# A change to a kernel

A Trainium2 kernel in raw Bass. Each change is traced through the code before it is run; then its result is given, and at the end why.

## The inputs

From the reference program:

~~~python
D_MODEL = 2048
BATCH = 1
SEQ = 256
DEPTH = 1
GRID_W = 64
MIX_WIDTH = D_MODEL
CONV_WIDTH = MIX_WIDTH // 2
NA_HEADS = 16
NA_HEAD_DIM = (MIX_WIDTH - CONV_WIDTH) // NA_HEADS
NA_WIDTH = NA_HEADS * NA_HEAD_DIM
CONV_KERNEL = 31
WIN_ROWS_MAX = 8
WIN_COLS = 16
D_FF = 4 * D_MODEL
IN_COLS = 2 * CONV_WIDTH + 3 * NA_WIDTH
RMS_EPS = 1e-6
LN_EPS = 1e-5
NEG_INF = -1e30
MLA_HEADS = 16
Q_LORA = 512
KV_LORA = 512
QK_NOPE = 128
QK_ROPE = 64
V_HEAD = 128
QK_HEAD = QK_NOPE + QK_ROPE
ROPE_THETA = 10000.0
Q_BLOCK = 128
SGU_WIDTH = D_MODEL
SGU_GROUPS = 8
SGU_GROUP_DIM = SGU_WIDTH // SGU_GROUPS
CHUNK = 128
PEER_HEADS = 8
N_KEYS = 128
N_EXPERTS = N_KEYS * N_KEYS
PEER_TOPK = 16
KEY_DIM = 128
TOKEN_BLOCK = 128
EPS = 1e-6
OFF_CQ = Q_LORA
OFF_CKV = OFF_CQ + KV_LORA
OFF_KPE = OFF_CKV + QK_ROPE
OFF_SGU = OFF_KPE + 2 * SGU_WIDTH
IN_COLS_2 = OFF_SGU + 2 * D_MODEL
_drawn_inputs = setup_inputs
def setup_inputs(seed=0):
    out = dict(first_inputs(seed))
    for name, value in second_inputs(seed + 1).items():
        if name != "x":
            out[name + "_2"] = value
    return out
def setup_inputs(seed=0):
    import zlib
    import numpy as np
    out = dict(_drawn_inputs(seed))
    spreads = {}
    factors = {'b_dw': 3.148,
     'conv_ln_b': 4.581,
     'rpb': 6.706,
     'g_norm1_2': 2.685,
     'g_q_a_2': 8.0,
     'g_kv_a_2': 5.564,
     'sgu_ln_g_2': 5.312,
     'sgu_ln_b_2': 26.381,
     'b_spatial_2': 3.853,
     'b_gate_2': 22.818,
     'g_norm2_2': 8.0}
    for name, (base, spread) in spreads.items():
        noise = np.random.default_rng([zlib.crc32(name.encode()), seed]).standard_normal(out[name].shape)
        drawn = base * np.exp(spread * noise) if base else spread * noise
        out[name] = __import__('jax').numpy.asarray(drawn.astype(out[name].dtype))
    for name, factor in factors.items():
        out[name] = (out[name] * factor).astype(out[name].dtype)
    return out
~~~

## The kernel

This version passes the check below. Parts that the changes do not touch are left out, as marked.

~~~python
from contextlib import ExitStack
import concourse.bass as bass
import numpy as np
from concourse import mybir
F32 = mybir.dt.float32
F32R = mybir.dt.float32r
I32 = mybir.dt.int32
U32 = mybir.dt.uint32
U8 = mybir.dt.uint8
ACT = mybir.ActivationFunctionType
ALU = mybir.AluOpType
AX = mybir.AxisListType
P = 128
T = 256
NH = T // P
D = 2048
# ... lines 17 to 19 left out
TAPS = 31
PADT = T + TAPS - 1
HEADS, HD = 16, 64
GRID_W, WR, WC = 64, 8, 16
# ... lines 24 to 27 left out
QK = NOPE + ROPE
LC = LORA // P
GROUPS, GD = 8, 256
PH, NKEYS, TOPK = 8, 128, 16
PICKS = PH * TOPK
# ... lines 33 to 36 left out
C_ID, C_NA, C_CAUSAL, C_TRIL, C_FREQ, C_IOTA = 0, 128, 384, 512, 640, 672
# ... lines 38 to 57 left out
    half = ROPE // 2
# ... lines 59 to 73 left out
class Core:
# ... lines 75 to 83 left out
        self.at = (nc.sbuf_base + 31) // 32 * 32
# ... lines 85 to 94 left out
        self.ps = ctx.enter_context(nc.psum_tensor("ps", [P, 8, 512], F32))
# ... lines 96 to 104 left out
        at = self.at if at is None else self.arena + at
        size = 4 * int(np.prod(shape[1:]))
        self.at = at + (size + 31) // 32 * 32
        return self.nc.alloc_sbuf_tensor_at(name, shape, dt, offset=at)
    def scratch(self, at, *buffers):
        self.at = self.arena + at
# ... lines 111 to 113 left out
    def new(self, *names):
        self.stage += 1
        sems = [self.nc.alloc_semaphore(f"{n}_{self.stage}") for n in names]
        self.past += sems
        return sems
# ... lines 119 to 131 left out
    def load_slab(self, sp, dma, tile, i, first=False):
# ... lines 133 to 173 left out
    for half in range(NH):
# ... lines 175 to 201 left out
def dense(core, name, n, source, evacuate, nexts, w=512, dve_slab=None, before=None,
          act_tile=None, dve_tile=None, act_slab=None, pool_part=None, after_slab=None, pe_slab=None, block=None, p0=0):
    nc, base, outs = core.nc, core.tiles, core.outs
    split = core.ahead
    core.ahead = 1 if nexts is not None else 0
# ... lines 207 to 310 left out
def rms_factor(nc, dve, step, ms, out, tmp, width, eps, mean_ready, rooted, k):
    nc.vector.tensor_scalar(ms, ms, 1.0 / width, eps, ALU.mult, ALU.add).then_inc(mean_ready, 1)
    dve.wait_ge(rooted, k)
# ... lines 314 to 318 left out
def newton_root(nc, step, ms, out, tmp):
    step(nc.vector.reciprocal(out, tmp))
    step(nc.vector.tensor_tensor(tmp, out, out, ALU.mult))
    step(nc.vector.tensor_tensor(tmp, tmp, ms, ALU.mult))
    step(nc.vector.tensor_scalar(tmp, tmp, -0.5, 1.5, ALU.mult, ALU.add))
    step(nc.vector.tensor_tensor(out, out, tmp, ALU.mult))
class Branch:
    pass
def residual_tile_stage(core, block, branch, eps, gain_name, junk, nexts=None, evacuate=None, next_w=512):
    nc, base, outs, x = core.nc, core.tiles, core.outs, core.x
    core.ahead = 1
    ms, rf, tmp, parts, parts_x = (core.small[:, a:b] for a, b in ((0, 2), (2, 4), (4, 6), (16, 24), (24, 32)))
    steps, mean_ready, rooted, x_ready, x_turned, x_high, x_low, x_sums = core.new(
# ... lines 332 to 383 left out
    def _(act):
        def high(q):
            for c in range(4 * q, 4 * q + 4):
                act.wait_ge(x_turned, c + 5)
                nc.scalar.activation(core.th[:, c, :], bank(c), ACT.Copy, scale=gain(c)).then_inc(x_high, 1)
        def high_first(half):
            o = slice(half * P, (half + 1) * P)
            for c in range(4):
                act.wait_ge(x_turned, 4 * half + c + 1)
                nc.scalar.activation(core.th[:, c, o], bank(c)[:, o], ACT.Copy, scale=gain(c)).then_inc(x_high, 1)
        def root(half):
            act.wait_ge(mean_ready, half + 1)
            nc.scalar.activation(tmp[:, half:half + 1], ms[:, half:half + 1], ACT.Sqrt).then_inc(rooted, 1)
        def squares(q):
            act.wait_ge(x_ready, 2 * q + 2)
            for half in range(NH):
                if q:
                    act.wait_ge(x_sums, 2 * q - 1 + half)
                nc.scalar.activation(junk[:, half, :], x[:, half, cols(q)], ACT.Square,
                                     accum_out=parts_x[:, 4 * half + q:4 * half + q + 1]).then_inc(x_sums, 1)
# ... lines 404 to 421 left out
        act.wait_ge(mean_ready, 3)
        nc.scalar.activation(tmp, ms, ACT.Sqrt).then_inc(rooted, 1)
# ... lines 424 to 429 left out
    def _(dve):
        step = Steps(dve, steps)
        def mean(sums):
            step(nc.vector.tensor_reduce(ms, sums.rearrange("p (h q) -> p h q", h=NH), AX.X, ALU.add))
            nc.vector.tensor_scalar(ms, ms, 1.0 / D, eps, ALU.mult, ALU.add).then_inc(mean_ready, 1)
        def branch_mean(half):
            dve.wait_ge(branch.squared, half + 1)
            mine = ms[:, half:half + 1]
            step(nc.vector.tensor_reduce(mine, parts[:, 4 * half:4 * half + 4], AX.X, ALU.add))
            nc.vector.tensor_scalar(mine, mine, 1.0 / D, eps, ALU.mult, ALU.add).then_inc(mean_ready, 1)
        def branch_factor(half):
            dve.wait_ge(rooted, half + 1)
            newton_root(nc, step, *(z[:, half:half + 1] for z in (ms, rf, tmp)))
        def add(q, halves=range(NH)):
# ... lines 444 to 485 left out
        dve.wait_ge(rooted, 3)
# ... lines 487 to 489 left out
def mlp_stage(core, block, w_up, w_down, gain_row, gains, total, gained, nexts, scratch, junk):
# ... lines 491 to 494 left out
    NT = D // 512
    done, core.ahead, LAST = RING + core.ahead, 1, QUARTERS - 1
# ... lines 497 to 500 left out
    with ExitStack() as local:
        core.local = local
        cleared, squared, turned, f_high, f_low, gains_in, added, summed, scaled = core.new(
# ... lines 504 to 509 left out
        def _(sp):
            sp.dma_start(gains[:], gain_row.partition_broadcast(P)).then_inc(gains_in, 16)
# ... lines 512 to 552 left out
        def _(act):
            def read_out(q, n):
                tile = q * (2 * NT) + (base + n)
                act.wait_ge(core.slabs_used, tile * RING + (RING + 2))
                for half in range(NH):
                    nc.scalar.activation(relu[:, n % 2, half, :], core.ps[:, 2 * (n % 2) + half, :],
                                         ACT.Relu, scale=core.factor[:, half:half + 1]).then_inc(core.outs_free, 1)
# ... lines 560 to 564 left out
            def square(n):
                act.wait_ge(core.outs_free, (LAST * (2 * NT) + outs + NT + n) * 2 + 6)
                for half in range(NH):
                    if n:
                        act.wait_ge(summed, 2 * n - 1 + half)
                    nc.scalar.activation(junk[:, half, :], total[:, half, n * 512:(n + 1) * 512], ACT.Square,
                                         accum_out=parts[:, 4 * half + n:4 * half + n + 1]).then_inc(summed, 1)
# ... lines 572 to 598 left out
        def _(dve):
# ... lines 600 to 612 left out
            def scale(n):
                dve.wait_ge(core.outs_free, (LAST * (2 * NT) + outs + NT + n) * 2 + 6)
                for half in range(NH):
                    c = slice(n * 512, (n + 1) * 512)
                    nc.vector.tensor_tensor(gained[:, half, c], total[:, half, c], gains[:, c], ALU.mult).then_inc(scaled, 1)
# ... lines 618 to 644 left out
    def last_square(act, half):
        act.wait_ge(last_read, half + 1)
        act.wait_ge(summed, 2 * NT - 2)
        nc.scalar.activation(junk[:, half, :], total[:, half, end], ACT.Square,
                             accum_out=parts[:, 4 * half + NT - 1:4 * half + NT]).then_inc(last_squared, 1)
# ... lines 650 to 658 left out
    def gain(dve, half):
# ... lines 660 to 662 left out
        nc.vector.tensor_tensor(gained[:, half, end], total[:, half, end], gains[:, end], ALU.mult).then_inc(scaled, 1)
# ... lines 664 to 672 left out
    half, r = row // (P // GRID_W), row % (P // GRID_W)
# ... lines 674 to 693 left out
        at = (0 if t < 4 else 2 * CW) + t % 4 * T
# ... lines 695 to 698 left out
def mixing_stage(core, block, ins, nexts, b):
    nc, base, outs, x = core.nc, core.tiles, core.outs, core.x
    w_in, w_out, rpb, gain_row = (ins[n][0] for n in ("w_in", "w_out", "rpb", "post_mix_g"))
    core.ahead = 1
    const_in, rows_in, taps_in, x_in, rows_turned, rows_copied, taps_turned, taps_copied = core.new(
        "const_in", "rows_in", "taps_in", "x_in", "rows_turned", "rows_copied", "taps_turned", "taps_copied")
    x_turned, x_high, x_low, x_sums, mean_ready, x_rooted, factored = core.new(
        "x_turned", "x_high", "x_low", "x_sums", "mean_ready", "x_rooted", "factor_steps")
    ms, tmp, x_parts = core.small[:, 0:2], core.small[:, 4:6], core.small[:, 24:32]
    scale, side = HD ** -0.5, (TAPS - 1) // 2
# ... lines 709 to 711 left out
    (mean, centred, squared, var, var_in, rooted, normed, sig, affine, silu, c_high, c_low, stat_steps) = core.new(
        "mean", "centred", "squared", "var", "var_in", "rooted", "normed", "sigmoid", "affine", "silu_ready", "conv_high",
        "conv_low", "stat_steps")
# ... lines 715 to 717 left out
    gains_in, summed, scaled = core.new("gain_rows_in", "squares_summed", "branch_scaled")
# ... lines 719 to 747 left out
    def _(sp):
# ... lines 749 to 758 left out
        for s in range(RING, MIX_SLABS):
# ... lines 760 to 764 left out
            if s == IN_SLABS + RING:
                sp.wait_ge(silu, 2)
                sp.dma_start(b.gains[:], gain_row.partition_broadcast(P)).then_inc(gains_in, 16)
# ... lines 768 to 770 left out
    def _(pool):
        nc.gpsimd.memset(b.ut[:, :, 0:side], 0.0).then_inc(pads, 1)
        nc.gpsimd.memset(b.ut[:, :, side + T:], 0.0).then_inc(pads, 1)
# ... lines 774 to 778 left out
        for odd in range(2):
            o = slice((1 - odd) * HD, (2 - odd) * HD)
            mine = core.const[o, C_ID + (1 - odd) * GRID_W:C_ID + (2 - odd) * GRID_W]
# ... lines 782 to 918 left out
    def _(act):
        def x_high_part(q):
            act.wait_ge(rows_copied, 1)
            for c in range(4 * q, 4 * q + 4):
                act.wait_ge(x_turned, c + 1)
                nc.scalar.activation(core.th[:, c, :], x_bank(c), ACT.Copy, scale=x_gain(c)).then_inc(x_high, 1)
        def x_squares(q):
            for half in range(NH):
# ... lines 927 to 929 left out
                nc.scalar.activation(b.x_squares[:, n % 2, :], x[:, half, q * 512:(q + 1) * 512], ACT.Square,
                                     accum_out=x_parts[:, 4 * half + q:4 * half + q + 1]).then_inc(x_sums, 1)
# ... lines 932 to 939 left out
        def read_out(t):
# ... lines 941 to 943 left out
            for half in range(NH):
                f = core.factor[:, half:half + 1]
                if t < 4:
                    if t >= 2:
                        act.wait_ge(gated_turned, t - 1)
                    nc.scalar.activation(b.raw[:, t % 2, half, T:], bank(t, half)[:, T:], ACT.Sigmoid,
                                         scale=f).then_inc(gates_ready, 1)
                elif t < 8:
# ... lines 952 to 955 left out
                    nc.scalar.activation(b.raw[:, t % 2, half, :], bank(t, half), ACT.Copy, scale=f).then_inc(core.outs_free, 1)
                else:
                    nc.scalar.activation(b.v[:, half, (t - 8) * 512:(t - 7) * 512], bank(t, half), ACT.Copy,
                                         scale=f).then_inc(core.outs_free, 1)
# ... lines 960 to 970 left out
        def lay_heads(u):
# ... lines 972 to 974 left out
            for odd in range(2):
                o = slice(odd * HD, (odd + 1) * HD)
                nc.scalar.activation(b.qk[o, u % 2, odd, 0], core.ps[o, 4, 0:T], ACT.Copy, scale=scale).then_inc(qk_laid, 1)
# ... lines 978 to 981 left out
        def exponents(h):
            for half in range(NH):
                act.wait_ge(masked, NH * h + half + 1)
                nc.scalar.activation(b.s[:, h % 2, half, :], b.s[:, h % 2, half, :], ACT.Exp,
                                     bias=b.peak[:, h % 2, half:half + 1], scale=-1.0,
                                     accum_out=b.total[:, h, half:half + 1]).then_inc(exps, 1)
        def even(h):
            act.wait_ge(inverted, h + 1)
            for half in range(NH):
                nc.scalar.activation(b.s[:, h % 2, half, :], b.s[:, h % 2, half, :], ACT.Copy,
                                     scale=b.inverse[:, h, half:half + 1]).then_inc(evened_act, 1)
        def squares_of_conv():
            for g in range(2):
                act.wait_ge(centred, g + 1)
                nc.scalar.activation(chunks(b.sq, g), chunks(b.xc, g), ACT.Square).then_inc(squared, 1)
        def sigmoids():
            for c in range(CC):
                act.wait_ge(normed, c // 4 + 1)
# ... lines 1000 to 1007 left out
        def square(t, half):
            if t > IN_TILES or half == 0:
                act.wait_ge(summed, t - IN_TILES)
            n = 4 * half + t - IN_TILES
            return nc.scalar.activation(b.junk[:, half, :], bank(t, half), ACT.Square, accum_out=parts[:, n:n + 1])
        def sums(t):
# ... lines 1014 to 1016 left out
            square(t, 1).then_inc(summed, 1)
            act.wait_ge(scaled, t - IN_TILES + 1)
            square(t, 0).then_inc(core.outs_free, 1)
        for s in range(MIX_SLABS):
# ... lines 1021 to 1029 left out
            if s == RING:
                x_squares(2)
                x_squares(3)
                act.wait_ge(mean_ready, 1)
                nc.scalar.activation(tmp, ms, ACT.Sqrt).then_inc(x_rooted, 1)
# ... lines 1035 to 1046 left out
            if s == laid_at[-1] + 4:
                act.wait_ge(var_in, 1)
                nc.scalar.activation(ROOT, VAR, ACT.Sqrt).then_inc(rooted, 1)
# ... lines 1050 to 1065 left out
    def _(dve):
# ... lines 1067 to 1077 left out
        def x_factor():
# ... lines 1079 to 1081 left out
            nc.vector.tensor_scalar(ms, ms, 1.0 / D, 1e-6, ALU.mult, ALU.add).then_inc(mean_ready, 1)
# ... lines 1083 to 1103 left out
        def mask_and_peak(h):
# ... lines 1105 to 1110 left out
            for half in range(NH):
                o = b.s[:, h % 2, half].rearrange("p (r k) -> p r k", k=GRID_W)
                i = core.ps[:, 5, half * T:(half + 1) * T].rearrange("p (r k) -> p r k", k=GRID_W)
                nc.vector.tensor_tensor_reduce(out=o, in0=i, in1=head_biases(h, half), scale=-1.0, scalar=3e38, op0=ALU.add,
                                               op1=ALU.min, accum_out=b.peak[:, h % 2, half:half + 1]).then_inc(masked, 1)
# ... lines 1116 to 1131 left out
        def deviation():
            step = Steps(dve, stat_steps)
            dve.wait_ge(rooted, 1)
# ... lines 1135 to 1139 left out
        def norm():
            r = MEAN.unsqueeze(1).broadcast_to([P, 4, T])
            for g in range(2):
                tt(chunks(b.xc, g), chunks(b.xc, g), r, ALU.mult).then_inc(normed, 1)
        def scale_conv():
            for c in range(CC):
                dve.wait_ge(normed, c // 4 + 1)
# ... lines 1147 to 1160 left out
        def branch_scale(t):
# ... lines 1162 to 1164 left out
            tt(b.mix[:, 0, cols(t)], bank(t, 0), b.gains[:, cols(t)], ALU.mult).then_inc(scaled, 1)
            dve.wait_ge(summed, t - IN_TILES + 1)
            tt(b.mix[:, 1, cols(t)], bank(t, 1), b.gains[:, cols(t)], ALU.mult).then_inc(core.outs_free, 1)
# ... lines 1168 to 1207 left out
    def last_square(act, half):
# ... lines 1209 to 1214 left out
        nc.scalar.activation(b.junk[:, half, :], bank(LAST_TILE, half), ACT.Square,
                             accum_out=parts[:, n:n + 1]).then_inc(last_squared, 1)
# ... lines 1217 to 1238 left out
def latent_hooks(core, lat, ch, cl, kr, cos, sin, positions, junk, few):
# ... lines 1240 to 1255 left out
    ms, rf, tmp = core.small[:, 0:4], core.small[:, 4:8], core.small[:, 8:12]
# ... lines 1257 to 1264 left out
    def by_scalar(act, slab):
        if slab < 2:
            act.wait_ge(core.outs_free, outs * 2 + 4)
            for j in (2 * slab, 2 * slab + 1):
                nc.scalar.activation(squares[:, j, :], latent(j), ACT.Square, accum_out=ms[:, j:j + 1]).then_inc(sums, 1)
        if slab == 2:
            act.wait_ge(mean_ready, 1)
            nc.scalar.activation(tmp, ms, ACT.Sqrt).then_inc(rooted, 1)
        if 7 <= slab < 11:
            for c in (2 * slab - 14, 2 * slab - 13):
                act.wait_ge(turned, c + 1)
                nc.scalar.activation(ch[:, c, :], bank(c), ACT.Copy, scale=core.v("g_q_a_2", c)).then_inc(high, 1)
# ... lines 1277 to 1283 left out
    def by_vector(dve, slab, step=[]):
# ... lines 1285 to 1287 left out
        if slab == 2:
            dve.wait_ge(sums, 4)
            rms_factor(nc, dve, step, ms, rf, tmp, LORA, 1e-6, mean_ready, rooted, 1)
        if slab == 3:
            for j in range(4):
                nc.vector.tensor_scalar(latent(j), latent(j), rf[:, j:j + 1], None, ALU.mult).then_inc(scaled, 1)
# ... lines 1294 to 1353 left out
    split, core.ahead = core.ahead, 1
# ... lines 1355 to 1411 left out
def sgu_hooks(core, u, v, w, g_rows, b_rows, w_in, g_in, b_in, scratch):
    nc = core.nc
    outs = core.outs
    (turned, w_ready, sums, sums_dve, centred, mean_ready, rooted, done, scaled, normed, mixed, read) = core.new(
        "turned", "w_ready", "sums_by_act", "sums_by_dve", "centred", "mean_ready", "rooted", "dve_done",
        "scaled", "normed", "mixed", "read")
    wt, junk = core.scratch(scratch, ("w_spatial_t", [P, GROUPS, P]), ("junk", [P, D]))
    mean, ms, rf, tmp = (core.small[:, k:k + 2] for k in (12, 14, 16, 18))
# ... lines 1420 to 1422 left out
    def by_tensor(pe, slab):
# ... lines 1424 to 1428 left out
        if slab in (6, 7, 10, 11):
            first = {6: 0, 7: 2, 10: 4, 11: 6}[slab]
            for g in (first, first + 1):
                pe.wait_ge(normed, g + 1)
# ... lines 1433 to 1440 left out
    def by_scalar(act, slab):
        if slab == 0:
            act.wait_ge(core.outs_free, outs * 2 + 4)
            nc.scalar.activation(junk[:], v[:, 0, :], ACT.Identity, accum_out=mean[:, 0:1]).then_inc(sums, 1)
        if slab in (2, 3):
            act.wait_ge(sums, slab - 1)
            act.wait_ge(centred, slab - 1)
            nc.scalar.activation(junk[:], v[:, slab - 2, :], ACT.Square, accum_out=ms[:, slab - 2:slab - 1]).then_inc(sums, 1)
        if slab == 4:
            act.wait_ge(mean_ready, 1)
            nc.scalar.activation(tmp, ms, ACT.Sqrt).then_inc(rooted, 1)
# ... lines 1452 to 1454 left out
        for half in range(NH):
# ... lines 1456 to 1459 left out
    def by_vector(dve, slab, step=[]):
# ... lines 1461 to 1463 left out
        if slab == 0:
            dve.wait_ge(core.outs_free, outs * 2 + 4)
            nc.vector.tensor_reduce(mean[:, 1:2], v[:, 1, :], AX.X, ALU.add).then_inc(sums_dve, 1)
        if slab == 1:
            dve.wait_ge(sums, 1)
            dve.wait_ge(sums_dve, 1)
# ... lines 1470 to 1478 left out
        if slab == 4:
            dve.wait_ge(sums, 3)
# ... lines 1481 to 1483 left out
        if 5 <= slab < 9:
# ... lines 1485 to 1489 left out
            for g in (2 * slab - 10, 2 * slab - 9):
                dve.wait_ge(scaled, 2 * g + 2)
                o = v[:, :, columns(g)]
                nc.vector.tensor_tensor(o, o, b_rows[:, columns(g)].unsqueeze(1).broadcast_to([P, NH, GD]),
                                        ALU.add).then_inc(normed, 1)
# ... lines 1495 to 1499 left out
def gates_and_heads_stage(core, block, source, b_gate, q, kv, kr, rotated, masks, ob, nexts, scratch, few, z_th, z_tl):
    nc, base, outs = core.nc, core.tiles, core.outs
    split, core.ahead = core.ahead, 1
# ... lines 1503 to 1505 left out
    scale = QK ** -0.5
    width = 3 * P
    spans = ((0, P), (P, T))
    with ExitStack() as local:
        core.local = local
# ... lines 1511 to 1520 left out
        after = Named()
        after.z_low = z_low
# ... lines 1523 to 1555 left out
        def merge_of(dve, t):
            dve.wait_ge(opened, t + 1)
            c = t % tiles
            mine = ob[:, :, c * 512:(c + 1) * 512]
            if t < tiles:
                nc.vector.tensor_tensor(mine, mine, g[:], ALU.mult).then_inc(scaled, 1)
            else:
                dve.wait_ge(normed, 2 * HEADS)
# ... lines 1564 to 1568 left out
                nc.vector.tensor_tensor(mine, mine, g[:], ALU.add).then_inc(merged, 1)
        after.read_out_last = lambda dve: read_out_of(dve, n - 1)
        after.merge_last = lambda dve: merge_of(dve, n - 1)
        after.turn, after.high, after.low = turn_merged, high_merged, low_merged
# ... lines 1573 to 1593 left out
        def _(pe):
            mm = nc.tensor.matmul
            def weigh_values(h):
                pe.wait_ge(probs_copied, h + 1)
                pe.wait_ge(normed, 2 * h)
# ... lines 1599 to 1644 left out
        def _(act):
            def step(k):
# ... lines 1647 to 1653 left out
                if 0 <= h < HEADS:
                    act.wait_ge(peaked, h + 1)
                    for half, (at, m) in enumerate(spans):
                        nc.scalar.activation(s[:, at:at + m], s[:, at:at + m], ACT.Exp, bias=peak[:, half:half + 1],
                                             accum_out=total[:, h, half:half + 1]).then_inc(exps, 1)
                h = k - 3
                if 0 <= h < HEADS:
                    act.wait_ge(inverted, h + 1)
                    act.wait_ge(qr_copied, min(k + 1, HEADS))
                    for half in range(NH):
                        nc.scalar.activation(key(h, half), core.ps[:, 7, half * VH:(half + 1) * VH], ACT.Copy,
                                             scale=inverse[:, h, half:half + 1]).then_inc(normed, 1)
# ... lines 1666 to 1676 left out
        after.open_last = lambda act: open_gates_of(act, n - 1)
# ... lines 1678 to 1718 left out
    half, h, v = u // PH, u % PH, core.nc.vector
# ... lines 1720 to 1738 left out
def experts_of_pairs(core, dve, step, u, sub, b):
# ... lines 1740 to 1747 left out
    step.all(v.scalar_tensor_tensor(out=b.expert_f[:], in0=b.keys_of[:, 0, where], scalar=float(NKEYS),
# ... lines 1749 to 1763 left out
def out_and_queries_stage(core, block, w_out, w_queries, gain_rows, keys_in_dram, x_home, peer_u, p, z, z_th, z_tl):
    nc, base, outs = core.nc, core.tiles, core.outs
    split, core.ahead = core.ahead, 0
    x, W = core.x, 512
    ms, tmp, parts = core.small[:, 0:2], core.small[:, 4:6], core.small[:, 16:24]
# ... lines 1769 to 1772 left out
    with ExitStack() as local:
        core.local = local
        (gains_in, keys_in, x_kept, x_turned, x_high, x_low, x_sums, mean_ready, rooted, factored, keys_turned,
         keys_copied, scored, scores_out, h2_ready, steps) = core.new(
            "gains_in", "keys_in", "x_kept", "x_turned", "x_high", "x_low", "x_sums", "mean_ready", "rooted",
            "factor_steps", "keys_turned", "keys_copied", "scored", "scores_out", "h2_ready", "pick_steps")
        p.x_kept, p.h2_ready = x_kept, h2_ready
        p.picked, = core.new("unit_picked")
        p.landed = core.new(*[f"row_landed{i}" for i in range(GR)])
        p.scores_out = scores_out
        def cols(q):
            return slice(q * W, (q + 1) * W)
# ... lines 1785 to 1787 left out
        def _(sp):
            for t in range(1, 8):
                for i in range(RING):
                    core.load_slab(sp, source(t), base + t, i)
                if t == 4:
                    sp.wait_ge(core.slabs_used, (base + 4) * RING + 2)
                    sp.dma_start(p.gains[:], gain_rows.partition_broadcast(P)).then_inc(gains_in, 16)
# ... lines 1795 to 1864 left out
        def _(act):
            def high(q):
                for c in range(4 * q, 4 * q + 4):
                    act.wait_ge(x_turned, c + 1)
                    nc.scalar.activation(p.th[:, c, :], bank(c), ACT.Copy, scale=gain(c)).then_inc(x_high, 1)
            def squares(q):
                act.wait_ge(core.outs_free, (q + outs) * 2 + 6)
                for half in range(NH):
                    n = NH * q + half
                    nc.scalar.activation(p.squares[:, n % 2, :], x[:, half, cols(q)], ACT.Square,
                                         accum_out=parts[:, 4 * half + q:4 * half + q + 1]).then_inc(x_sums, 1)
# ... lines 1876 to 1889 left out
            def copy_scores(t):
                act.wait_ge(factored, 6)
                for half in range(NH):
                    act.wait_ge(scored, 2 * t + half + 1)
                    nc.scalar.activation(p.sub[:, half, 4 * t:4 * t + 4, :],
                                         core.ps[:, 4 + half, :].rearrange("p (j n) -> p j n", j=4), ACT.Copy,
                                         scale=core.factor[:, half:half + 1]).then_inc(scores_out, 1)
            for s in range(8 * RING):
# ... lines 1898 to 1912 left out
                if s == 20:
                    act.wait_ge(mean_ready, 1)
                    nc.scalar.activation(tmp, ms, ACT.Sqrt).then_inc(rooted, 1)
# ... lines 1916 to 1932 left out
        def _(dve):
# ... lines 1934 to 1944 left out
            def norm_h2(half):
                dve.wait_ge(gains_in, 16)
                nc.vector.scalar_tensor_tensor(out=p.h2[:, half, :], in0=x[:, half, :],
                                               scalar=core.factor[:, half:half + 1], in1=p.gains[:],
# ... lines 1949 to 1953 left out
            for s in range(8 * RING):
# ... lines 1955 to 1968 left out
                if s == 19:
                    dve.wait_ge(x_sums, 2 * 4)
                    step(nc.vector.tensor_reduce(ms, parts.rearrange("p (h q) -> p h q", h=NH), AX.X, ALU.add))
                    nc.vector.tensor_scalar(ms, ms, 1.0 / D, 1e-6, ALU.mult, ALU.add).then_inc(mean_ready, 1)
                if s == 20:
                    dve.wait_ge(rooted, 1)
                    newton_root(nc, step, ms, core.factor, tmp)
# ... lines 1976 to 1983 left out
def peer_stage(core, block, p, peer_u, peer_v, counts, gain, out):
    nc = core.nc
    UNITS, KB, SLOTS, HALF = NH * PH, 1024, 6, D // 2
    PIECE, WHOLE, SPLIT = 896, 640, 512
    SUMMED = WHOLE + SPLIT
    PARTS = ((0, WHOLE // 2), (WHOLE // 2, WHOLE // 2), (WHOLE, SPLIT))
    X_ADDED_BEFORE = 3 * NKEYS // 4
    v_rows = peer_v.rearrange("(a b) d -> a b d", a=NKEYS)
    v_pieces = peer_v.rearrange("e (c n) -> (e c) n", c=2)
    with ExitStack() as local:
        core.local = local
        (done, freed, shifted, exped, gelued, weighted, turned, columns, rows_hot, rows_one, hot_used, distant, read,
         iota_in, sums_in, x_back, gain_in, sums, mean_ready, rooted, normed, stored, final, piece_used,
         pieces_indexed, slab_used, quarters_turned, quarters_laid, rows_dotted) = core.new(
            "dve_done", "rows_used", "shifted", "exponentiated", "gelued", "weighted", "picks_turned",
            "columns_copied", "rows_hot", "rows_one", "hot_used", "distant", "spread_read", "iota_in",
            "sums_in", "x_back", "gain_in", "x_sums", "mean_ready", "rooted", "normed",
# ... lines 2001 to 2006 stand in the diff
        landed, rows = p.landed, p.rows
        place = core.place
        h2_turned = place("h2_turned", [P, DC, P], at=0)
        row_turned = place("row_turned", [P, DC, P], at=8 * KB)
        by_expert = place("by_expert", [P, NKEYS, P], at=-48 * KB)
        by_token = place("by_token", [P, P, NKEYS], at=16 * KB)
        apart_first = place("apart_first", [P, 32, 2, NKEYS], U8, at=40 * KB)
        apart_last = place("apart_last", [P, 16, 2, NKEYS], U8, at=48 * KB)
        apart_rest = place("apart_rest", [P, 80, 2, NKEYS], U8, at=52 * KB)
        junk = place("junk", [P, 2, D], at=16 * KB)
        row_hot = place("row_hot", [P, 8, NKEYS], at=80 * KB)
        col_hot = place("col_hot", [P, 8, NKEYS], at=84 * KB)
# ... lines 2019 to 2021 left out
        summed = place("x_and_pieces", [P, NH, PIECE], at=-85 * KB)
        pieces = place("expert_pieces", [P, GR, PIECE], at=-78 * KB)
        w_split = place("weights_high_low", [P, 2, 2, NH, P], F32R, at=80 * KB)
        v_split = place("slab_high_low", [P, 2, 2, SPLIT], F32R, at=84 * KB)
        piece_at = (core.const[:, C_TRIL:C_TRIL + PICKS].bitcast(U32), place("piece_index", [P, PICKS], U32, at=92 * KB)[:])
        piece_f = (core.const[:, C_TRIL:C_TRIL + PICKS], place("piece_number", [P, PICKS], at=92 * KB)[:])
        gains = place("g_final_rows", [P, D], at=-32 * KB)
        result = place("result", [P, NH, D], at=-24 * KB)
        iota = core.const[:, C_NA:C_NA + NKEYS]
        weight = core.const[:, C_NA + NKEYS:C_NA + NKEYS + NH * PICKS]
        left = place("x_summed", [P, NH, SUMMED], at=-48 * KB)
        ms, rf, tmp, sums_of = core.small[:, 0:2], core.small[:, 2:4], core.small[:, 4:6], core.small[:, 16:24]
        rows_out = out.rearrange("(h p) d -> p h d", p=P)
        def half_of(half):
            return slice(half * PICKS, (half + 1) * PICKS)
# ... lines 2037 to 2051 left out
        def _(sp):
            sp.dma_start(iota, counts).then_inc(iota_in, 16)
            for m in range(SLOTS):
                sp.wait_ge(freed, NH * PICKS + (4 * SUMMED * (m + 1) - 1) // (4 * D) + 1)
                sp.dma_start(slabs[:, m], v_rows[:, m, PIECE:D]).then_inc(slab_in[m], 16)
            sp.wait_ge(freed, NH * PICKS + 5)
            sp.wait_ge(p.x_kept, 16)
            sp.dma_start(summed[:], rows_out[:, :, 0:PIECE]).then_inc(sums_in, 16)
            for m in range(SLOTS, NKEYS):
                sp.wait_ge(slab_used, m - SLOTS + 1)
                sp.dma_start(slabs[:, m % SLOTS], v_rows[:, m, PIECE:D]).then_inc(slab_in[m % SLOTS], 16)
                if m == NKEYS // 2:
# ... lines 2064 to 2071 stand in the diff
        def _(pool):
            for n in range(GR, UNITS * TOPK):
                if n % TOPK == 0:
                    pool.wait_ge(p.picked, n // TOPK + 1)
                pool.wait_ge(*row_read(n - GR))
                gather_row(nc, p, n, peer_u)
            pool.wait_ge(freed, NH * PICKS + GR)
            pool.wait_ge(pieces_indexed, NH)
            for n in range(UNITS * TOPK):
                if n >= GR:
                    pool.wait_ge(piece_used, n - GR + 1)
# ... lines 2083 to 2087 left out
        def _(dve):
            step, final_step = Steps(dve, done), Steps(dve, final)
# ... lines 2090 to 2095 left out
            def share(half):
                dve.wait_ge(exped, half + 1)
                step(nc.vector.tensor_reduce(p.total[:], tops(half), AX.X, ALU.add))
# ... lines 2099 to 2104 left out
            def weighted_rows(at):
                dve.wait_ge(hot_used, P + at + 4)
                t = token_of(at)
                nc.vector.scalar_tensor_tensor(out=row_hot[:, at % 8:at % 8 + 4, :], in0=apart(t, 4, 0), scalar=0.0,
                                               in1=turned_w[:, t:t + 4].unsqueeze(2).broadcast_to([P, 4, NKEYS]),
                                               op0=ALU.is_equal, op1=ALU.mult).then_inc(rows_hot, 4)
            def index_pieces():
                step.all(*[nc.vector.scalar_tensor_tensor(out=piece_f[half], in0=p.keys_of[:, 0, half_of(half)], scalar=float(NKEYS),
# ... lines 2113 to 2122 left out
            def dot(n):
# ... lines 2124 to 2127 left out
                nc.vector.tensor_tensor_reduce(out=junk[:, k % 2, :], in0=rows[:, n % GR, :], in1=p.h2[:, n // PICKS, :],
                                               scale=1.0, scalar=0.0, op0=ALU.mult, op1=ALU.add,
                                               accum_out=weight[:, n:n + 1]).then_inc(freed, 1)
            def diagonal(n):
# ... lines 2132 to 2134 left out
                nc.vector.tensor_tensor_reduce(out=junk[:, k % 2, 0:P], in0=core.ps[:, (7, 5)[i % 2], 0:P],
                                               in1=core.ident, scale=1.0, scalar=0.0, op0=ALU.mult, op1=ALU.add,
                                               accum_out=weight[:, n:n + 1]).then_inc(freed, 1)
# ... lines 2138 to 2158 left out
            def add_piece(n):
                dve.wait_ge(piece_landed[n % GR], n // GR * 16 + 16)
                if n >= NH:
                    dve.wait_ge(piece_used, n - NH + 1)
                half, c = n % NH, n % NH * PICKS + n // NH
                nc.vector.scalar_tensor_tensor(out=summed[:, half, :], in0=pieces[:, n % GR, :], scalar=weight[:, c:c + 1],
                                               in1=summed[:, half, :], op0=ALU.mult, op1=ALU.add).then_inc(piece_used, 1)
# ... lines 2166 to 2175 left out
                    nc.vector.tensor_tensor(w_split[:, m % 2, 1, half, :], experts_of(half, m),
                                            w_split[:, m % 2, 0, half, :].bitcast(F32), ALU.subtract).then_inc(split_low, 1)
                dve.wait_ge(split_high, 3 * m + 3)
                nc.vector.tensor_tensor(v_split[:, m % 2, 1, :], slabs[:, m % SLOTS, WHOLE:],
                                        v_split[:, m % 2, 0, :].bitcast(F32), ALU.subtract).then_inc(split_low, 1)
            added = P // 8
            for m in range(NKEYS):
                low_parts(m)
                upto = P // 8 + (NH * PICKS - P // 8) * (m + 1) // NKEYS
                for n in range(added, upto):
                    add_piece(n)
# ... lines 2187 to 2202 stand in the diff
            def turn(half):
                pe.wait_ge(p.picked, (half + 1) * PH)
                if half:
                    pe.wait_ge(columns, 2)
                for n in range(2):
                    last = nc.tensor.transpose(core.ps[:, 6, n * P:(n + 1) * P], p.keys_of[:, n, half_of(half)], core.ident)
                last.then_inc(turned, 1)
                pe.wait_ge(weighted, half + 1)
                nc.tensor.transpose(core.ps[:, 6, 2 * P:3 * P], weight[:, half_of(half)], core.ident).then_inc(turned, 1)
            def spread(g, half, i):
                n = half * P + i
# ... lines 2214 to 2219 left out
            def slab(m):
                pe.wait_ge(slab_in[m % SLOTS], m // SLOTS * 16 + 16)
                first, end = m == 0, m == NKEYS - 1
                for half in range(NH):
                    for q, (at, n) in enumerate(PARTS[:2]):
# ... lines 2225 to 2228 left out
                for half in range(NH):
# ... lines 2230 to 2234 left out
                    if half == NH - 1 or end:
                        last.then_inc(slab_used, 1)
            def add_x():
                pe.wait_ge(x_back, 16)
                for half in range(NH):
                    for q, (at, n) in enumerate(PARTS):
# ... lines 2241 to 2263 left out
            for i, n in enumerate(PE_ROWS):
# ... lines 2265 to 2274 left out
            for m in range(NKEYS):
# ... lines 2276 to 2279 left out
        def _(act):
            def hot_by_scalar(count, t, at):
                act.wait_ge(hot_used, t + (at + 4))
                for w in range(2):
                    for i in range(4):
                        n = at + i
                        nc.scalar.activation((row_hot, col_hot)[w][:, n % 8, :], iota, ACT.Abs, scale=-1.0,
                                             bias=turned_keys[:, w, bass.ds(t + n, 1)]).then_inc(distant, 1)
                act.wait_ge(distant, count)
                for w in range(2):
                    hot = (row_hot, col_hot)[w][:, at % 8:at % 8 + 4, :]
                    nc.scalar.activation(hot, hot, ACT.Relu, scale=-1.0, bias=1.0).then_inc(
                        (rows_one, cols_hot[at % 8 // 4])[w], 4)
                act.wait_ge(rows_one, t + (at + 4))
                for i in range(4):
                    n = at + i
                    nc.scalar.activation(row_hot[:, n % 8, :], row_hot[:, n % 8, :], ACT.Copy,
                                         scale=turned_w[:, bass.ds(t + n, 1)]).then_inc(rows_hot, 1)
# ... lines 2298 to 2301 left out
            def measure_distances():
                for at in range(P):
                    t = token_of(at)
                    for w in range(2):
                        nc.scalar.activation(apart(t, 1, w), iota, ACT.Abs, scale=-1.0,
                                             bias=turned_keys[:, w, t:t + 1]).then_inc(distances_made, 1)
            def hot_columns(at):
# ... lines 2309 to 2311 left out
                nc.scalar.activation(col_hot[:, at % 8:at % 8 + 4, :], apart(token_of(at), 4, 1), ACT.Relu, scale=-1.0,
                                     bias=1.0).then_inc(cols_hot[at % 8 // 4], 4)
            def read_tokens(at):
                act.wait_ge(hot_used, P + at + 12)
                if at == 0:
                    act.wait_ge(freed, NH * PICKS + GR)
# ... lines 2318 to 2320 left out
            def exponentiate(half):
                act.wait_ge(shifted, half + 1)
                mine = p.top[:, half * PH:(half + 1) * PH, :]
                nc.scalar.activation(mine, mine, ACT.Exp).then_inc(exped, 1)
            def gelu(half):
                act.wait_ge(freed, (half + 1) * PICKS + GR)
                mine = weight[:, half_of(half)]
                nc.scalar.activation(mine, mine, ACT.Gelu_apprx_tanh).then_inc(gelued, 1)
# ... lines 2329 to 2342 left out
            for i, n in enumerate(PE_ROWS):
# ... lines 2344 to 2369 left out
            for at in range(0, P, 4):
                read_tokens(at)
                if at + 8 < P:
                    hot_columns(at + 8)
            act.wait_ge(read, 2 + 2 * P // 4)
            for m in range(NKEYS):
                act.wait_ge(slab_in[m % SLOTS], m // SLOTS * 16 + 16)
                if m >= 2:
                    act.wait_ge(slab_used, m - 1)
                for half in range(NH):
                    nc.scalar.copy(w_split[:, m % 2, 0, half, :], experts_of(half, m)).then_inc(split_high, 1)
# ... lines 2381 to 2397 stand in the diff
        KB = 1024
        place = core.place
        w_in, w_out, w_up, w_down = (ins[n][0] for n in ("w_in", "w_out", "w_up", "w_down"))
        w_in2, w_out2 = ins["w_in_2"][0], ins["w_out_2"][0]
        w_peer_q = ins["w_peer_q_2"][0].rearrange("d h k -> d (h k)")
        m = Named()
        m.raw = place("raw_pairs", [P, 2, NH, 512], at=0)
        m.raw_sq = place("sigmoids", [P, CC, T], at=0)
        m.conv = place("conv", [P, CC, T], at=8192)
        m.ut = place("gated_turned", [P, CC, PADT], at=16384)
        m.xc = place("centred", [P, CC, T], at=16384)
# ... lines 2409 to 2420 left out
        m.gains = place("post_mix_g_rows", [P, D], at=16384)
# ... lines 2422 to 2425 left out
        def scale_to(dst, func=ACT.Copy):
            def evacuate(act, t, half, psum):
                return nc.scalar.activation(dst[:, half, bass.ds(t * 512, psum.shape[-1])], psum, func,
                                            scale=core.factor[:, half:half + 1])
# ... lines 2430 to 2444 left out
        dense(core, "shared_key", 1, None, lambda act, t, half, psum: nc.scalar.activation(
            lat[:, half, KPE:], psum[:, 0:ROPE], ACT.Copy, scale=core.factor[:, half:half + 1]),
# ... lines 2447 to 2453 left out
        sgu_in = core.new("w_spatial_in", "ln_g_in", "ln_b_in")
# ... lines 2455 to 2486 left out
        after = gates_and_heads_stage(core, block, gate_source, ins["b_gate_2"][0], q, kv, kr, rotated, causal3[:], z_u,
                                      tile_view(w_out2, 0), 73 * KB, 92 * KB, z_th, z_tl)
# ... lines 2489 to 2496 left out
        (p.best_at, p.rest, p.cand, p.cand_rest, p.best_f, p.top, p.top_at, p.place_u, p.place_f, p.one_hot, p.expert_f,
         p.index, p.total) = (place(*b) for b in (
            ("best_at", [P, 2, TOPK], U32), ("rest", [P, 2, NKEYS]), ("cand", [P, TOPK * TOPK]),
            ("cand_rest", [P, TOPK * TOPK]), ("best_f", [P, 2, TOPK]), ("top", [P, NH * PH, TOPK]),
            ("top_at", [P, TOPK], U32), ("place_u", [P, 2, TOPK], U32), ("place_f", [P, 2, TOPK]),
            ("one_hot", [P, 2, TOPK, TOPK]), ("expert_f", [P, TOPK]), ("index", [P, NH * PICKS], U32),
            ("total", [P, PH])))
        p.squares = place("squares", [P, 2, 512], at=44 * KB)
        p.sub = place("key_scores", [P, NH, 2 * PH, NKEYS], at=48 * KB)
        p.h2 = place("h2", [P, NH, D], at=64 * KB)
        p.gains = place("g_norm2_rows", [P, D], at=80 * KB)
        p.keys_of = place("keys_of", [P, 2, NH * PICKS], at=88 * KB)
# ... lines 2509 to 2511 left out
        peer_stage(core, block, p, ins["peer_u_2"][0], ins["peer_v_2"][0], ins["shape_constants"][:, C_IOTA:C_IOTA + NKEYS],
# ... lines 2513 to 2539 left out
~~~

## The check

Each version is built for the chip and then run in the instruction-level simulator with its race detector on. The run must end, and the outputs must be finite and agree with the reference within bounds. A version can fail by a data race, a semaphore race, a deadlock, NaN or inf, wrong values, a read of memory that it has not written, or a refusal by the build. The simulator fills memory that was never written with NaN and refuses most reads of bytes that still belong to an earlier tile.

## Change 1, to the kernel above

~~~diff
--- before.py
+++ after.py
@@ -2001,6 +2001,7 @@
             "stored", "final_steps", "pieces_used", "pieces_indexed", "expert_slabs_used",
             "row_quarters_turned", "row_quarters_laid", "rows_dotted")
         distances_made, split_high, split_low = core.new("distances_made", "experts_high", "experts_low")
+        pieces_gained, pieces_normed = core.new("pieces_gained", "pieces_normed")
         cols_hot = core.new("cols_hot_low", "cols_hot_high")
         slab_in = core.new(*[f"expert_slab_in{i}" for i in range(SLOTS)])
         piece_landed = core.new(*[f"piece_landed{i}" for i in range(GR)])
@@ -2064,8 +2065,8 @@
                     sp.dma_start(left[:], rows_out[:, :, PIECE:D]).then_inc(x_back, 16)
                     sp.dma_start(gains[:], gain.partition_broadcast(P)).then_inc(gain_in, 16)
             for half in range(NH):
-                for at, count in ((slice(PIECE, D), 3), (slice(0, PIECE), 4)):
-                    sp.wait_ge(normed, 4 * half + count)
+                for at, ready, count in ((slice(0, PIECE), pieces_normed, 1), (slice(PIECE, D), normed, len(PARTS))):
+                    sp.wait_ge(ready, count * (half + 1))
                     sp.dma_start(rows_out[:, half, at], result[:, half, at]).then_inc(stored, 16)
             sp.wait_ge(stored, 16 * 2 * NH)
         @block.gpsimd
@@ -2187,16 +2188,20 @@
                 added = upto
             dve.wait_ge(gain_in, 16)
             for half in range(NH):
-                mine = slice(half, half + 1)
-                dve.wait_ge(sums, 3 * NH + half + 1)
-                final_step(nc.vector.tensor_reduce(ms[:, mine], sums_of[:, 4 * half:4 * half + 4], AX.X, ALU.add))
-                nc.vector.tensor_scalar(ms[:, mine], ms[:, mine], 1.0 / D, 1e-6, ALU.mult, ALU.add).then_inc(mean_ready, 1)
-                dve.wait_ge(rooted, half + 1)
-                newton_root(nc, final_step, ms[:, mine], rf[:, mine], tmp[:, mine])
-                for side, at, n in [(core.ps[:, 3 * half + q, 0:n], PIECE + at, n) for q, (at, n) in enumerate(PARTS)] + [
-                        (summed[:, half, :], 0, PIECE)]:
-                    nc.vector.scalar_tensor_tensor(out=result[:, half, at:at + n], in0=side, scalar=rf[:, mine],
-                                                   in1=gains[:, at:at + n], op0=ALU.mult, op1=ALU.mult).then_inc(normed, 1)
+                dve.wait_ge(sums, half + 1)
+                nc.vector.tensor_tensor(summed[:, half, :], summed[:, half, :], gains[:, 0:PIECE], ALU.mult).then_inc(
+                    pieces_gained, 1)
+            dve.wait_ge(sums, NH + NH * len(PARTS))
+            final_step(nc.vector.tensor_reduce(ms, sums_of.rearrange("p (h q) -> p h q", h=NH), AX.X, ALU.add))
+            nc.vector.tensor_scalar(ms, ms, 1.0 / D, 1e-6, ALU.mult, ALU.add).then_inc(mean_ready, 1)
+            dve.wait_ge(rooted, 1)
+            newton_root(nc, final_step, ms, rf, tmp)
+            for half in range(NH):
+                for q, (at, n) in enumerate(PARTS):
+                    nc.vector.scalar_tensor_tensor(out=result[:, half, PIECE + at:PIECE + at + n],
+                                                   in0=core.ps[:, 3 * half + q, 0:n], scalar=rf[:, half:half + 1],
+                                                   in1=gains[:, PIECE + at:PIECE + at + n], op0=ALU.mult,
+                                                   op1=ALU.mult).then_inc(normed, 1)
         @block.tensor
         def _(pe):
             mm = nc.tensor.matmul
@@ -2381,17 +2386,21 @@
                 nc.scalar.copy(v_split[:, m % 2, 0, :], slabs[:, m % SLOTS, WHOLE:]).then_inc(split_high, 1)
             nc.scalar.activation(core.small[:, 60:61], core.ident[:, 0:1], ACT.Sqrt).then_inc(distant, 1)
             for half in range(NH):
+                act.wait_ge(piece_used, NH * PICKS - NH + half + 1)
+                nc.scalar.activation(result[:, half, 0:PIECE], summed[:, half, :], ACT.Square,
+                                     accum_out=sums_of[:, 4 * half + 3:4 * half + 4]).then_inc(sums, 1)
+            for half in range(NH):
                 act.wait_ge(slab_used, NKEYS + half)
                 for q, (at, n) in enumerate(PARTS):
                     nc.scalar.activation(result[:, half, PIECE + at:PIECE + at + n], core.ps[:, 3 * half + q, 0:n], ACT.Square,
                                          accum_out=sums_of[:, 4 * half + q:4 * half + q + 1]).then_inc(sums, 1)
+            act.wait_ge(mean_ready, 1)
+            nc.scalar.activation(tmp, ms, ACT.Sqrt).then_inc(rooted, 1)
+            act.wait_ge(final, 6)
             for half in range(NH):
-                act.wait_ge(piece_used, NH * PICKS - NH + half + 1)
-                nc.scalar.activation(result[:, half, 0:PIECE], summed[:, half, :], ACT.Square,
-                                     accum_out=sums_of[:, 4 * half + 3:4 * half + 4]).then_inc(sums, 1)
-            for half in range(NH):
-                act.wait_ge(mean_ready, half + 1)
-                nc.scalar.activation(tmp[:, half:half + 1], ms[:, half:half + 1], ACT.Sqrt).then_inc(rooted, 1)
+                act.wait_ge(pieces_gained, half + 1)
+                nc.scalar.activation(result[:, half, 0:PIECE], summed[:, half, :], ACT.Copy,
+                                     scale=rf[:, half:half + 1]).then_inc(pieces_normed, 1)
 def build(nc, ins, out):
     with ExitStack() as ctx:
         core = Core(nc, ctx)
~~~

### Trace

1. The hunks in order.
- Semaphores: `pieces_gained` and `pieces_normed` are allocated.
- SP tail: the store of columns 0:896 now waits on `pieces_normed` (1, 2) and goes first; the store of 896:2048 waits on `normed` (3, 6).
- DVE tail: `summed` is multiplied by `gains[:, 0:PIECE]` in place, one `pieces_gained` per half. Mean and root are done once for both halves on [P, 2] slices. Six PSUM reads (banks 0 to 5) follow.
- ACT tail: the squares of `summed` move ahead of the PSUM squares. One Sqrt serves both halves, then `wait_ge(final, 6)`, then two Copies of `summed` into `result[:, half, 0:PIECE]`.

2. SP counts. DVE increments `normed` three times per half and `len(PARTS)` is 3, so the waits are 3 and 6. The old 4 per half included the piece instruction, which is gone. ACT increments `pieces_normed` once per half, so the waits are 1 and 2. Four DMAs each add 16 to `stored`; the final wait is 16 * 2 * 2 = 64. The two instructions of a half cover 0:896 and 896:2048, the whole row. Counts close.

3. `sums` increments. All eight come from ACT: 1 and 2 from the piece squares, 3 to 8 from the PSUM squares. The Trainium skill's PSUM page calls the ScalarE queue strict FIFO, and one engine makes every increment, so `sums >= 1` means half 0's square and `sums >= 2` half 1's. The last DVE wait is NH + NH * 3 = 8. The old waits of 7 and 8 are removed along with the order that needed them.

4. Is `summed` final before ACT squares it? PICKS is 128, so the waits are 256 - 2 + 1 = 255 and 256. `add_piece(n)` has half = n % 2 and increments `piece_used` once on completion: n = 254 is half 0's last add, n = 255 is half 1's. The loop: `added` starts at 16. At m = 0 `upto` is 16 + 240 // 128 = 17. At m = 63 it is 16 + 120 = 136. At m = 126 it is 16 + 238 = 254, and at m = 127 it is 256. Each wait names the correct add.

5. Is the in-place gain ordered with its neighbours? DVE overwrites half 0 after `sums >= 1`, so ACT's square has read it. That square waited for `piece_used >= 255`, so DVE's own last add to half 0 has landed; half 1 follows with 256 and `sums >= 2`. The VectorE page warns that DRAIN does not protect a same-engine read-after-write, but here the path through ACT's semaphore does. `gains` is covered by `dve.wait_ge(gain_in, 16)` in front of the loop. Both inputs are SBUF tensors over partitions starting at 0, so no quadrant difference arises.

6. The moved squares write `result` earlier than before, while slabs 126 and 127 may still be in the PE. Does that overwrite live data? `result` sits at -24 KB with 16 KB; `by_expert` spans -48 to +16 KB and overlaps it. `result[:, 0, 0:896]` is -24 to -20.5 KB; half 1's piece is -16 to -12.5 KB. A `by_expert` row of one m is 512 B, so these are m = 48 to 54 and m = 64 to 70. `experts_of` is left out. However, SP loads `gains` at -32 KB, m = 32 to 47, halfway through the slab loop, and `left` at -48 KB in the same place; that fits only the indexing of `by_expert` by its middle dimension.

7. Are the reads of those rows over? On ACT itself, iteration m = 127 ran `act.wait_ge(slab_used, 126)`. `slab_used` rises once per slab until the last, so slabs 0 to 125 are finished on the PE. DVE's `low_parts` for m up to 127 precede add 254 on its in-order queue, whose completion ACT awaits. ACT's own copies for m = 48 to 70 were followed by `split_high` waits on DVE before those adds. Slabs 126 and 127 read `by_expert` at 15 to 16 KB, outside `result`. `by_token` begins at 16 KB. `left` occupies -48 to -39 KB and `gains` -32 to -24 KB, touching neither piece. The line declaring `slabs` is left out; its SP waits on `freed` tie it to the gathered rows, whose fifth wait guards `summed` at -85 KB, so it appears to lie below that. This suspicion closes.

8. Mean. `sums_of` is eight columns, viewed as [P, 2, 4] and reduced to [P, 2]. Columns 4 * half + 0..2 come from PSUM squares and 4 * half + 3 from pieces: all eight are written before `sums >= 8`. `tensor_scalar` writes `ms` and increments `mean_ready` to 1; ACT waits for 1 and writes both columns of `tmp`; `rooted` reaches 1, and DVE waits for 1. DVE's own write of `ms` is ordered for `newton_root` by this round trip. No printed wait still asks for 2 of either.

9. Is `final >= 6` the finished `rf`? One step is the reduce; `newton_root` has five: reciprocal, multiply, multiply, tensor_scalar, multiply. The sixth writes `out`, which is `rf`. The `Steps` body is left out, but the same sum appears in `out_and_queries_stage`, where the reduce plus `newton_root` matches `act.wait_ge(factored, 6)`. No printed line uses `final_step` elsewhere. ACT reads `rf[:, half:half + 1]` as scale only after that wait. DVE's reads of `rf` follow the same `final_step` as before, with the same dependency on `Steps` holding the next instruction.

10. ACT Copy. It reads `summed` after `pieces_gained >= half + 1`, so the gained values have landed. It writes where ACT's Square wrote junk; that Square's completion was seen by DVE through `sums` before `pieces_gained` rose, so the write-after-write is ordered. SP's store waits for the Copy. The value is summed * gain * rf, the same product in another order. A per-partition scale on Copy is already used in this kernel, and SBUF operands are legal for ScalarE.

11. PSUM. ACT reads banks 0 to 2 after `slab_used >= 128`, banks 3 to 5 after 129; with `if half == NH - 1 or end` the last slab increments twice, giving 129. DVE reads banks 0 to 5 only after `sums >= 8`, when ACT's PSUM reads are finished. ACT's later Copies touch SBUF alone, so ACT and DVE cannot meet in a bank. DVE's six writes to `result[:, half, 896:]` follow ACT's squares into the same bytes through `sums`.

12. Deadlock? ACT waits for `piece_used` 255 after finishing all splits. DVE's last `low_parts` needs `split_high >= 384`, which ACT's loop has already issued. PE's last slabs need only splits and loads. DVE then waits for `sums` 1 and 2, which ACT gives before any `slab_used` wait of its tail, then for 8, then `rooted`. ACT waits for `mean_ready`, then `final`, then `pieces_gained`, all issued by DVE in order without waiting on the Copies. SP's first store wait needs ACT only. No cycle.

13. DRAM. Stores to `rows_out` come after the loads of `summed` and `left`: the adds consume the former, PE's `x_back` wait the latter. The piece store for a half comes after `final`, hence after all slabs. Semaphore space grows by two; the total in use cannot be formed from the printed lines.

14. Weighing. No fault was found. The riskiest access is the earlier Square into `result`, over `by_expert` rows 48 to 70, closed by `act.wait_ge(slab_used, m - 1)` at m = 127. The remaining doubts are the omitted `Steps` body and the semaphore total. The forecast is a pass.

Verdict before the run: it passes the check (chance of passing: 90 in 100).

### Result

The version passed the check. It also gave the right result on a Trainium2 chip.

## Why change 1 passed

A near version was refused by the build:

~~~text
AssertionError: custom_op TENSOR_TENSOR_REDUCE: in0 and in1 are both PSUM; copy one to SBUF first
  line 2552, in kernel: build(nc, ins, out)
  line 2527, in build: peer_stage(core, block, p, ins["peer_u_2"][0], ins["peer_v_2"][0], ins["shape_constants"][:, C_IOTA:C_IOTA + NKEYS],
  line 2088, in peer_stage: @block.vector
  line 2197, in _: nc.vector.tensor_tensor_reduce(out=result[:, 1, PIECE + at:PIECE + at + n], in0=side, in1=side, scale=1.0,
~~~

From that version to this one (the hunks that bear on the fault; one other is left out):

~~~diff
--- before.py
+++ after.py
@@ -2192,12 +2192,5 @@
                 nc.vector.tensor_tensor(summed[:, half, :], summed[:, half, :], gains[:, 0:PIECE], ALU.mult).then_inc(
                     pieces_gained, 1)
-            dve.wait_ge(slab_used, NKEYS + 1)
-            for q, (at, n) in enumerate(PARTS):
-                side = core.ps[:, 3 + q, 0:n]
-                nc.vector.tensor_tensor_reduce(out=result[:, 1, PIECE + at:PIECE + at + n], in0=side, in1=side, scale=1.0,
-                                               scalar=0.0, op0=ALU.mult, op1=ALU.add,
-                                               accum_out=sums_of[:, 4 + q:5 + q]).then_inc(sums_dve, 1)
-            dve.wait_ge(sums_dve, len(PARTS))
-            dve.wait_ge(sums, NH + len(PARTS))
+            dve.wait_ge(sums, NH + NH * len(PARTS))
             final_step(nc.vector.tensor_reduce(ms, sums_of.rearrange("p (h q) -> p h q", h=NH), AX.X, ALU.add))
             nc.vector.tensor_scalar(ms, ms, 1.0 / D, 1e-6, ALU.mult, ALU.add).then_inc(mean_ready, 1)
@@ -2397,8 +2390,9 @@
                 nc.scalar.activation(result[:, half, 0:PIECE], summed[:, half, :], ACT.Square,
                                      accum_out=sums_of[:, 4 * half + 3:4 * half + 4]).then_inc(sums, 1)
-            act.wait_ge(slab_used, NKEYS)
-            for q, (at, n) in enumerate(PARTS):
-                nc.scalar.activation(result[:, 0, PIECE + at:PIECE + at + n], core.ps[:, q, 0:n], ACT.Square,
-                                     accum_out=sums_of[:, q:q + 1]).then_inc(sums, 1)
+            for half in range(NH):
+                act.wait_ge(slab_used, NKEYS + half)
+                for q, (at, n) in enumerate(PARTS):
+                    nc.scalar.activation(result[:, half, PIECE + at:PIECE + at + n], core.ps[:, 3 * half + q, 0:n], ACT.Square,
+                                         accum_out=sums_of[:, 4 * half + q:4 * half + q + 1]).then_inc(sums, 1)
             act.wait_ge(mean_ready, 1)
             nc.scalar.activation(tmp, ms, ACT.Sqrt).then_inc(rooted, 1)
~~~

The easiest place to break was the squares of the PSUM halves. In the near version DVE took half 1 with `tensor_tensor_reduce(... in0=side, in1=side ...)`, where `side = core.ps[:, 3 + q, 0:n]`. The build refused it: "in0 and in1 are both PSUM; copy one to SBUF first".

The deciding rule is stated by the message. The Trainium skill's PSUM page agrees that a VectorE instruction may take at most one tensor input from PSUM, and adds that trn2 reads the second as zeros. The near version on a chip is not run.

Here ACT squares both halves: `nc.scalar.activation(... core.ps[:, 3 * half + q, 0:n], ACT.Square, accum_out=...)`, which has one tensor input. DVE still reads banks 0 to 5, but in `scalar_tensor_tensor` with `in0=core.ps[...]` and `in1=gains[...]`. `gains` is in SBUF and `rf` is a pointer scalar from `core.small`.

The order also holds. ACT gives 2 + 6 = 8 increments of `sums`, matching `dve.wait_ge(sums, NH + NH * len(PARTS))`. The in-place gain waits for `sums >= half + 1`. ACT reads `rf` after `act.wait_ge(final, 6)`, one reduce plus five Newton steps. The passing run and the right chip result agree with this.

The trace in hindsight. The forecast was right. Steps 3 to 5 and 9 to 11 carry it: the increments of `sums`, the in-place gain, the six `final` steps and the PSUM order. Step 7 is wrong in "whose fifth wait guards `summed`": six `freed` waits come in the slab loop, so the one before the load of `summed` is the seventh, and its value is 256 + 5 = 261. The placing of `slabs` in that step is a guess on a left-out line. Step 9 leans on the unseen `Steps` body, step 6 on the unseen `experts_of`. Steps 10 and 11 did not count the PSUM inputs of the DVE instructions, the rule the near version broke; each of the six that read PSUM has one. The pass settles the build doubts, such as the semaphore total.

To carry over. When sums of squares of matmul output are shared out between ScalarE and VectorE, count the tensor inputs from PSUM in each VectorE instruction, since squaring a PSUM tile as both `in0` and `in1` is refused. Then recount the waits on the shared semaphore.
